# Transformer layers: RWKV and gMLP mixing, mixture of experts, SSD, attention

A Trainium2 kernel in Tile, and a series of changes to it. Each change is traced through the code, then its result is given.

The kernel runs three stages, `first`, `moe` and `second`, over 512 tokens held as eight feature tiles of [128, 512]. In `first`, `rms` sums the squares of the input tiles `xin` on TensorE, `ada_half` forms the first 16 modulation columns of `mod`, and `modulate` writes each normalised tile as an `xh`/`xl` pair of F32R parts that `mm3` multiplies with split weights. The RWKV and gMLP tasks are generators, and `Weave` fixes the order in which their instructions are written, under the `after` sets. Tile adds the semaphores and gives each tile a slot of its tag: `act` has eight slots per tag, and the scratch tiles made by `t` in pool `rt` have two. The eight `xin` tiles carry the name `xl`, so they share the tag of the low parts that `modulate` writes later.

## The inputs

The reference program's inputs, by name, type and shape:

~~~text
x: float32 [1, 512, 1024]
c: float32 [1, 1024]
ada_w: float32 [1, 1024, 6144]
ada_b: float32 [1, 6144]
norm1_g: float32 [1, 1024]
w_in: float32 [1, 1024, 2720]
gmlp_ln_w: float32 [1, 512]
gmlp_ln_b: float32 [1, 512]
gmlp_ws: float32 [1, 8, 128, 128]
gmlp_bs: float32 [1, 8, 128]
rwkv_mu: float32 [1, 1696]
rwkv_w0: float32 [1, 512]
rwkv_w2: float32 [1, 32, 512]
rwkv_a0: float32 [1, 512]
rwkv_a2: float32 [1, 32, 512]
rwkv_g2: float32 [1, 96, 512]
rwkv_k_k: float32 [1, 512]
rwkv_k_a: float32 [1, 512]
rwkv_r_k: float32 [1, 8, 64]
rwkv_gn_w: float32 [1, 512]
rwkv_gn_b: float32 [1, 512]
w_out: float32 [1, 1024, 1024]
norm2_g: float32 [1, 1024]
router_group_w: float32 [1, 1024, 4]
router_group_b: float32 [1, 4]
router_expert_w: float32 [1, 1024, 32]
router_expert_b: float32 [1, 32]
moe_w_gate: float32 [1, 32, 1024, 512]
moe_w_up: float32 [1, 32, 1024, 512]
moe_w_down: float32 [1, 32, 512, 1024]
final_norm_g: float32 [1024]
p_2: float32 [2, 1, 512, 256]
w_in_mix_2: float32 [1, 1024, 5648]
ssd_conv_w_2: float32 [1, 4, 1536]
ssd_conv_b_2: float32 [1, 1536]
ssd_dt_bias_2: float32 [1, 16]
ssd_a_log_2: float32 [1, 16]
ssd_d_2: float32 [1, 16]
ssd_norm_w_2: float32 [1, 1024]
sc_conv_w_2: float32 [1, 3, 1024]
w_out_mix_2: float32 [1, 2048, 1024]
w_qkv_2: float32 [1, 1024, 1536]
b_qkv_2: float32 [1, 1536]
attn_sinks_2: float32 [1, 16]
w_o_2: float32 [1, 1024, 1024]
b_o_2: float32 [1, 1024]
ln_mix_g_2: float32 [2, 1024]
ln_mix_b_2: float32 [2, 1024]
w_ffn_gate_2: float32 [2, 1024, 2816]
w_ffn_up_2: float32 [2, 1024, 2816]
w_ffn_down_2: float32 [2, 2816, 1024]
ln_ffn_g_2: float32 [2, 1024]
ln_ffn_b_2: float32 [2, 1024]
w_ple_2: float32 [2, 256, 1024]
w_ple_gate_2: float32 [2, 1024, 1024]
b_ple_gate_2: float32 [2, 1024]
~~~

## The kernel

This version passes the check below. Parts that the changes do not touch are left out, as marked.

~~~python
import math
from contextlib import ExitStack
from itertools import zip_longest
import numpy as np
import concourse.bass as bass
import concourse.tile as tile
from concourse import mybir
F32 = mybir.dt.float32
F32R = mybir.dt.float32r
BF16 = mybir.dt.bfloat16
I32 = mybir.dt.int32
U32 = mybir.dt.uint32
AF = mybir.ActivationFunctionType
OP = mybir.AluOpType
AX = mybir.AxisListType
PSUM = bass.MemoryType.PSUM
T = 512
WT = 1024
D = 1024
DC = D // 128
E05 = math.exp(-0.5)
ALPHA = 4.0 ** 0.25
PV = {}
_pv_n = 0
def _pv(name, cols):
    global _pv_n
    PV[name] = (_pv_n, cols)
    _pv_n += cols
# ... lines 29 to 36 left out
NPV = _pv_n
_zr = 1024
WIN_GROUPS = [np.arange(_zr + 1536, _zr + 1664), np.arange(_zr + 1568, _zr + 1696)]
# ... lines 40 to 43 left out
WIN_HEAD = [((0, 1), range(4)), ((2, 3), range(4)), ((4,), range(8)), ((0, 1), range(4, 8)), ((2, 3), range(4, 8))]
WOUT_A = 6
def k_split(n, kk=8):
    return [min(WT // n, kk - k) for k in range(0, kk, WT // n)]
def pack_cols(w, groups):
    out = []
    for g in groups:
        k = 0
        for kt in k_split(len(g), w.shape[0] // 128):
            out.append(w[k * 128:(k + kt) * 128][:, g].reshape(kt, 128, len(g)).transpose(1, 0, 2).reshape(128, -1))
            k += kt
    return np.concatenate(out, axis=1)
CONST = {}
# ... lines 57 to 92 left out
CONSTS = {n: _const_array(n) for n in ("c0", "c1", "c2", "c3")}
QPERM = np.concatenate([np.arange(64 * h, 64 * h + 64) for c_ in range(2) for i_ in range(4)
# ... lines 95 to 98 left out
    def pv(v):
        return np.asarray(v).reshape(-1, 128).T
# ... lines 101 to 148 left out
class Core:
    def __init__(self, tc, ctx, A):
        self.tc, self.nc, self.A, self.ctx = tc, tc.nc, A, ctx
        nc = self.nc
        pool = lambda **k: ctx.enter_context(tc.tile_pool(**k))
        self.cp = pool(name="cp", bufs=1)
        self.psx = None
        self.pvt = self.cp.tile([128, NPV], F32, name="pvt")
        nc.sync.dma_start(self.pvt, A["pv"])
        self.cst = {}
        self.const("c0", self.cp)
    def const(self, n, pool):
        self.cst[n] = pool.tile([128, CONSTS[n].shape[1]], F32, name="cst_" + n)
        self.nc.sync.dma_start(self.cst[n], self.A[n])
    def c(self, n):
        w, o, m = CONST[n]
        return self.cst[w][:, o:o + m]
    def pv(self, n, i=None):
        o, m = PV[n]
        return self.pvt[:, o:o + m] if i is None else self.pvt[:, o + i:o + i + 1]
    def open_x(self):
        self.xs = ExitStack()
        self.xp = self.xs.enter_context(self.tc.tile_pool(name="xp", bufs=1, side="right", reuse_waits="tile"))
        self.x = self.xp.tile([128, DC, T], F32, name="x")
    def close_x(self):
        self.xs.close()
    def banks(self, **n):
        if self.psx:
            self.psx.close()
        self.psx = ExitStack()
        self.ctx.push(self.psx)
        self.psp = {k: self.psx.enter_context(self.tc.tile_pool(name="ps_" + k, bufs=v, space=PSUM))
                    for k, v in n.items()}
    def weights(self, es, raw, hi, lo):
        self.raw, self.hip, self.lop = ([es.enter_context(self.tc.tile_pool(name=n, bufs=b, reuse_waits="tile"))]
                                        for n, b in (("raw", raw), ("hip", hi), ("lop", lo)))
    def mm(self):
        return self.psp["mm"].tile([128, T], F32, name="mm")
    def aux(self, tag="aux"):
        return self.psp[tag].tile([128, T], F32, name=tag)
    def wtile(self, pools, dt, name):
        return pools[0].tile([128, WT], dt, name=name)
    def load(self, src, kt, n):
        r = self.wtile(self.raw, F32, "raw")
        self.nc.sync.dma_start(r[:, :kt * n].rearrange("p (k n) -> p k n", k=kt), src)
        return r, kt, n
    def conv(self, r, kt, n):
        nc = self.nc
        m = kt * n
        hi, lo = self.wtile(self.hip, F32R, "whi"), self.wtile(self.lop, F32R, "wlo")
        nc.scalar.activation(hi[:, :m], r[:, :m], AF.Copy)
        nc.vector.tensor_tensor(lo[:, :m], r[:, :m], hi[:, :m], op=OP.subtract)
        return [(hi[:, i * n:(i + 1) * n], lo[:, i * n:(i + 1) * n]) for i in range(kt)]
    def prep(self, src, kt, n):
        return self.conv(*self.load(src, kt, n))
    def prep_cols(self, w, c0, n, k0=0, kn=None):
        kn = kn or w.shape[0] // 128
        per = WT // n
        out = []
        k = k0
        while k < k0 + kn:
            kt = min(per, k0 + kn - k)
            out += self.prep(w[k * 128:(k + kt) * 128, c0:c0 + n].rearrange("(k p) n -> p k n", p=128), kt, n)
            k += kt
        return out
    def mm3(self, ps, w, xh, xl, start, stop):
        nc = self.nc
        h, l = w
        nc.tensor.matmul(ps, h, xh, start=start, stop=False)
        nc.tensor.matmul(ps, h, xl, start=False, stop=False)
        nc.tensor.matmul(ps, l, xh, start=False, stop=stop)
    def split(self, src, xh, xl):
        self.nc.scalar.activation(xh, src, AF.Copy)
        self.nc.vector.tensor_tensor(xl, src, xh, op=OP.subtract)
    def linear(self, ws, x, evac, k_outer=False):
        n = ws[0][0].shape[1]
        nm = n // 128
        K = len(ws)
# ... lines 227 to 234 left out
        else:
            for m in range(nm):
# ... lines 237 to 239 left out
                evac(m, ps)
    def rsqrt(self, v, r0, tmp=None):
        nc = self.nc
        nc.scalar.activation(r0, v, AF.Abs_reciprocal_sqrt)
        if tmp is None:
            nc.vector.tensor_tensor(v, v, r0, op=OP.mult)
            nc.vector.scalar_tensor_tensor(v, v, -0.5, r0, op0=OP.mult, op1=OP.mult)
        else:
            nc.scalar.activation(tmp, r0, AF.Square)
            nc.vector.scalar_tensor_tensor(v, v, -0.5, tmp, op0=OP.mult, op1=OP.mult)
        nc.vector.scalar_tensor_tensor(r0, v, 1.5, r0, op0=OP.add, op1=OP.mult)
        return r0
class Weave:
    HOP = 0.15
    def __init__(self, tc):
        self.tc = tc
        self.now, self.done, self.tasks, self.beats, self.free = 0.0, set(), [], [], dict(v=0.0, a=0.0)
    def add(self, name, gen, after=(), pace=None, lead=0.0):
        self.tasks.append(dict(name=name, gen=gen, after=set(after), ready=None, pace=pace, lead=lead))
    def beat(self, gen, start, period):
        self.beats.append([start, period, gen])
    def then(self, ops):
        at = self.now
        for op in ops.split():
            at = max(at + self.HOP, self.free[op[0]]) + float(op[1:])
            self.free[op[0]] = at
        return at + self.HOP if ops else at
    def run(self, until=None):
        while any(t["name"] == until for t in self.tasks) if until else self.tasks:
            for b in self.beats:
                while b[0] <= self.now and b[2]:
# ... lines 271 to 273 left out
                    else:
                        self.then("v0.66")
            can = [t for t in self.tasks if t["after"] <= self.done]
            for t in can:
                if t["ready"] is None:
                    t["ready"] = self.now
            t = min(can, key=lambda t: t["ready"] - (t["lead"] if t["ready"] <= self.now else 0.0))
            self.now = max(self.now, t["ready"])
            r = next(t["gen"], None)
            if r is None:
                self.tasks.remove(t)
                self.done.add(t["name"])
# ... lines 286 to 290 left out
                if len(r) > 2:
                    self.then(r[2])
    def end(self):
        for b in self.beats:
            for _ in b[2] or ():
                pass
def rms(K, t, xs):
    nc, c = K.nc, K.c
    ss = K.aux()
    for k in range(DC):
        sq = t(k % 2)
        nc.scalar.activation(sq, xs[k], AF.Square)
        nc.tensor.matmul(ss, c("ones"), sq, start=(k == 0), stop=(k == DC - 1))
    v = t(2)
    nc.vector.tensor_scalar(v, ss, 1.0 / D, 1e-6, op0=OP.mult, op1=OP.add)
    return K.rsqrt(v, t(3), t(0))
def first(K, dbg):
    tc, nc, A = K.tc, K.nc, K.A
    K.banks(mm=2, aux=2, inv=1, ix=1, it=1, seq=1)
    es = ExitStack()
    K.weights(es, 3, 3, 3)
    pool = lambda **k: es.enter_context(tc.tile_pool(**k))
    act = pool(name="act", bufs=8)
    er = ExitStack()
    rw = er.enter_context(tc.tile_pool(name="rw", bufs=1))
    rw2 = er.enter_context(tc.tile_pool(name="rw2", bufs=3))
    rt_ = ExitStack()
    rt = rt_.enter_context(tc.tile_pool(name="rt", bufs=2))
    t = lambda n: rt.tile([128, T], F32, name="s_" + n, bufs=2)
    pvt = K.pvt
    K.const("c1", rw)
    c, pv = K.c, K.pv
    xin = []
    for h in range(2):
        for i in range(4):
            k = 4 * h + i
            xt = act.tile([128, T], F32, name="xl")
            nc.sync.dma_start(xt, A["xT"][128 * k:128 * k + 128, :])
            xin.append(xt)
    mod = K.cp.tile([128, 48], F32, name="mod")
    def ada_half(f):
        acc = rw.tile([128, 512], F32, name="acc")
        pr = K.aux("seq")
        for k in range(8):
            r1, r2 = t(("cs", "kk")[k % 2]), t(("sg", "a")[k % 2])
            for r, o in ((r1, 512 * f), (r2, 1024 + 512 * f)):
                nc.sync.dma_start(r, A["ada_w"][k * 128:(k + 1) * 128, o:o + 512])
            if k == 0:
                nc.vector.tensor_scalar(acc, r1, pv("c", 0), None, op0=OP.mult)
            else:
                nc.vector.scalar_tensor_tensor(acc, r1, pv("c", k), acc, op0=OP.mult, op1=OP.add)
            nc.tensor.matmul(pr[:1], pv("c", k), r2, start=(k == 0), stop=(k == 7))
            yield
        row = t("dm")
        nc.scalar.activation(row[:1], pr[:1], AF.Copy)
        pm = K.aux()
        for i in range(4):
            nc.tensor.matmul(pm[:, i:i + 1], acc[:, i * 128:(i + 1) * 128], c("ones")[:, :1], start=True, stop=True)
        for i in range(4):
            nc.tensor.matmul(pm[:, 4 + i:5 + i], row[:1, i * 128:(i + 1) * 128], c("ones")[:1, :1],
                             start=True, stop=True)
        nc.vector.tensor_tensor(mod[:, :16].rearrange("p (m f i) -> p m f i", m=2, f=2)[:, :, f],
                                pm[:, :8].rearrange("p (m i) -> p m i", m=2),
                                pv("ada_b")[:, :16].rearrange("p (m f i) -> p m f i", m=2, f=2)[:, :, f], op=OP.add)
    def ada_steps(c0, n):
        acc = rw.tile([128, n], F32, name="acc")
# ... lines 357 to 367 left out
        o = c0 // 128
        nc.vector.tensor_tensor(mod[:, o:o + m], ps[:, :m], pv("ada_b")[:, o:o + m], op=OP.add)
    h = []
    def modulate(f):
        G = K.cp.tile([128, 4], F32, name=f"nG{f}")
        nc.vector.scalar_tensor_tensor(G, mod[:, 8 + 4 * f:12 + 4 * f], 1.0, pv("norm1_g")[:, 4 * f:4 * f + 4],
                                       op0=OP.add, op1=OP.mult)
        for i in range(4):
            k = 4 * f + i
            x, sk = nt_(k % 2), mod[:, k:k + 1]
            nc.vector.scalar_tensor_tensor(x, xin[k], G[:, i:i + 1], rinv, op0=OP.mult, op1=OP.mult)
            xh = act.tile([128, T], F32R, name="xh")
            xl = act.tile([128, T], F32R, name="xl")
            nc.scalar.activation(xh, x, AF.Identity, bias=sk)
            nc.vector.scalar_tensor_tensor(xl, x, sk, xh, op0=OP.add, op1=OP.subtract)
            h.append((xh, xl))
    nt_ = lambda i: t(("bt", "dm", "kt", "e1")[i])
    rinv = rms(K, nt_, xin)
    for _ in ada_half(0):
        pass
    off = [0]
    for g in WIN_GROUPS:
        off.append(off[-1] + len(g) * 8)
    def win_head(i):
        return K.prep(A["w_in"][:, i * WT:(i + 1) * WT].rearrange("p (k n) -> p k n", k=8), 8, 128)
    def win(g):
        n = len(WIN_GROUPS[g])
        ws, o = [], off[g]
        for kt in k_split(n):
            ws += K.prep(A["w_in"][:, o:o + kt * n].rearrange("p (k n) -> p k n", k=kt), kt, n)
            o += kt * n
        return ws
    def wout(m):
        if m < 8:
            o = m * WOUT_A * 128
            return K.prep(A["w_out_a"][:, o:o + WOUT_A * 128].rearrange("p (k n) -> p k n", k=WOUT_A), WOUT_A, 128)
        m -= 8
        return K.prep(A["w_out_b"][m * 128:(m + 1) * 128, None, :], 1, 1024)
    groups = dict(v0=[14], v1=[15], u=[16, 17, 18, 19], **{f"L{j}": [3 * j + 2, 3 * j + 3, 3 * j + 4] for j in range(4)})
    todo = [lambda i=i: win_head(i) for i in range(5)] + [lambda g=g: win(g) for g in sum((groups[n] for n in DENSE), [])] + [lambda m=m: wout(m) for m in range(10)]
    made = []
    AHEAD = 2
    def take():
        while todo and len(made) < AHEAD + 1:
            made.append(todo.pop(0)())
        return made.pop(0)
    omm = rw.tile([128, 14], F32, name="omm")
    o = PV["mu_l0"][0]
    nc.vector.tensor_scalar(omm, pvt[:, o:o + 14], -1.0, 1.0, op0=OP.mult, op1=OP.add)
    oka = rw.tile([128, 4], F32, name="oka")
    nc.vector.tensor_scalar(oka, pv("k_a"), -1.0, 1.0, op0=OP.mult, op1=OP.add)
    def shift(ps, out, name, i):
        col = PV[name][0] + i
        nc.scalar.activation(out, ps, AF.Copy, scale=omm[:, col - o:col - o + 1])
        nc.vector.scalar_tensor_tensor(out[:, 1:], ps[:, :T - 1], pvt[:, col:col + 1], out[:, 1:],
                                       op0=OP.mult, op1=OP.add)
    wa2 = rw.tile([64, 512], F32, name="wa2")
    nc.gpsimd.dma_start(wa2, A["wa2"])
    g2 = rw.tile([128, 512], F32, name="g2")
    nc.gpsimd.memset(g2[:32], 0.0)
    nc.gpsimd.dma_start(g2[32:], A["g2"])
    lx = rw.tile([128, T], F32, name="lx")
    lg = rw.tile([128, T], F32, name="lg")
    heads = [K.mm(), K.mm(), K.aux("inv"), K.aux("ix"), K.aux("it")]
    def head(ms, f, tiles):
        for i in range(4):
            for m in ms:
                w = tiles[m][i] if m < 4 else tiles[m][4 * f + i]
                K.mm3(heads[m], w, *h[4 * f + i], start=(f + i == 0), stop=(f + i == 4))
                yield
# ... lines 438 to 456 left out
    Z = {}
    yT = {}
    keep = lambda n: rw2.tile([128, T], F32, name="q_" + n)
    for _ in head((2, 3, 4), 1, tiles):
        pass
    for m in range(3):
        Z[0, m] = rt.tile([128, T], F32, name="z_" + "rkv"[m])
        shift(heads[2 + m], Z[0, m], ("mu_r", "mu_k", "mu_v")[m], 0)
    def lin_pair(j):
        for m in range(3):
            ws = take()
            ps = K.mm()
            for k in range(8):
                K.mm3(ps, ws[k], *h[k], start=(k == 0), stop=(k == 7))
                if k < 7:
                    yield (0.64, "", "a0.95 v1.13") if k == 0 else (0.64, "")
            o = rt.tile([128, T], F32, name="z_" + "rkv"[m])
            shift(ps, o, ("mu_r", "mu_k", "mu_v")[m], j)
            Z[j, m] = o
            yield (0.64, "", "a0.57 v0.66") if m < 2 else (0.64, "a0.57 v0.66")
    c8 = lambda t: t.rearrange("p (c t) -> p c t", t=64)
    HS = (slice(0, 64), slice(64, 128))
    CC = [slice(i * 64, (i + 1) * 64) for i in range(8)]
    mb = lambda n, w=8: c(n)[:, None, :].to_broadcast([128, w, 64])
    ST = {}
    def prod(l, r, same=False, bank="aux"):
        ps = K.aux(bank)
        for cc in CC:
            for s in HS:
                nc.tensor.matmul(ps[s, cc], l[s, cc], r[s] if same else r[s, cc], start=True, stop=True)
        return ps
    def tok(src, o):
        ps = K.aux()
        for cc in CC:
            for s in HS:
                nc.tensor.matmul(ps[s, cc], src[s, cc], c("i64")[s], start=True, stop=True)
        nc.scalar.activation(o, ps, AF.Copy)
        return o
    def rwkv_a(j):
# ... lines 496 to 515 left out
        fc = rw2.tile([128, 8], F32, name="q_fc")
# ... lines 517 to 524 left out
        e1 = t("cs")
        nc.scalar.activation(e1, dm, AF.Exp, scale=-E05)
        nc.scalar.activation(dm, dm, AF.Exp, scale=E05)
        nc.scalar.activation(sg, sg, AF.Exp, scale=-E05)
        nc.scalar.activation(fc[:, :7], fc[:, :7], AF.Exp, scale=-E05)
        e1i, ep = dm, sg
        art = rw2.tile([128, 8, 2, 64], F32, name="q_art")
        nc.vector.tensor_tensor(kk, kk, ri, op=OP.mult)
        nc.vector.tensor_tensor(bt, kk, a, op=OP.mult)
        nc.vector.tensor_tensor(art[:, :, 1, :], c8(r), c8(e1), op=OP.mult)
        nc.vector.tensor_tensor(bt, bt, e1i, op=OP.mult)
        nc.vector.scalar_tensor_tensor(art[:, :, 0, :], c8(kk), -1.0, c8(ep), op0=OP.mult, op1=OP.mult)
        yield 0, "a1.8 a0.52 v0.66 v0.66 v0.6 v0.6 v0.6 v0.66 v0.66", "a1.8 a0.52 a0.52 a0.1"
        btt = tok(bt, keep("btt"))
        yield 1.28, "", "a0.5"
        nt = rw.tile([128, T], F32, name="s_nt", bufs=2)
        arb = keep("arb")
        def within(src, oa, orr):
            for hf in range(2):
                ps = K.aux()
                pq = ps.rearrange("p (c u t) -> p c u t", c=4, u=2)
                for ci in range(4):
                    ch = hf * 4 + ci
                    for s in HS:
                        nc.tensor.matmul(ps[s, ci * 128:(ci + 1) * 128], src[s, CC[ch]],
                                         art[s, ch].rearrange("p u t -> p (u t)"), start=True, stop=True)
                fs = slice(hf * 4, hf * 4 + 4)
                nc.vector.tensor_tensor(c8(oa)[:, fs, :], pq[:, :, 0, :], mb("mu64", 4), op=OP.mult)
                nc.vector.tensor_tensor(c8(orr)[:, fs, :], pq[:, :, 1, :], mb("mui64", 4), op=OP.mult)
                yield 1.1, "", "v0.34 v0.34"
        yield from within(bt, nt, arb)
        ST[j] = dict(nt=nt)
        nc.scalar.activation(a, a, AF.Identity, scale=pv("k_a", j), bias=oka[:, j:j + 1])
        k2 = a
        nc.vector.tensor_tensor(k2, k, a, op=OP.mult)
# ... lines 560 to 564 left out
        vt = tok(v, t("sg"))
        yield 1.28, "a0.7 v0.6 v0.6", "v0.66 a0.5"
        ktt = tok(kt, t("dm"))
        yield 1.28, "", "a0.5"
        aak, ark = t("cs"), t("e1")
        yield from within(kt, aak, ark)
        ps = K.aux()
        nc.tensor.matmul(ps, c("bd"), k2, start=True, stop=True)
        bon = keep("bon")
        nc.vector.tensor_tensor(bon, ps, v, op=OP.mult)
        yield 0.85, "", "v0.6"
        S = keep("S")
        nc.scalar.activation(S, prod(ktt, vt), AF.Copy)
        yield 1.28, "", "a0.5"
        U, y1 = keep("U"), rw2.tile([128, T], F32, name="q_y1", bufs=4)
        nc.scalar.activation(U, prod(aak, vt), AF.Copy)
        yield 1.28, "", "a0.5"
        nc.scalar.activation(y1, prod(vt, ark), AF.Copy)
        yield 1.28, "", "a0.5"
        ST[j].update(art=art, bon=bon, btt=btt, S=S, arb=arb, U=U, y1=y1, fc=fc)
    def part(t, sz, w):
        return t.rearrange("p (c b u s) -> p c b u s", c=8, u=2, s=sz)[:, :, :, w, :]
    def rwkv_inv(j):
        nt = ST[j]["nt"]
        X, XT = rw.tile([128, T], F32, name="s_X"), keep("XT")
        nc.vector.tensor_tensor(c8(XT), c8(nt), mb("lv1"), op=OP.mult)
        nc.vector.tensor_tensor(c8(XT), c8(XT), mb("i64"), op=OP.add)
        ps = prod(nt, c("i64"), same=True, bank="inv")
        nc.vector.tensor_tensor(c8(X), c8(ps), mb("lv1"), op=OP.mult)
        nc.vector.tensor_tensor(c8(X), c8(X), mb("i64"), op=OP.add)
        yield 1.28, "v0.6 v0.6"
        for sz in (2, 4, 8, 16, 32):
            P = rw.tile([128, T], F32, name="s_P")
            nc.vector.tensor_tensor(c8(P), c8(prod(nt, X, bank="inv")), mb(f"lv{sz}"), op=OP.mult)
            yield 1.28, "v0.6"
            if sz < 32:
                px = prod(XT, P, bank="ix")
                nc.vector.tensor_tensor(part(X, sz, 0), part(X, sz, 0), part(px, sz, 0), op=OP.add)
                yield 1.28, "", "v0.36"
            pt = prod(P, XT, bank="it")
            nc.vector.tensor_tensor(part(XT, sz, 1), part(XT, sz, 1), part(pt, sz, 1), op=OP.add)
            yield 1.28, "v0.36"
        ST[j]["XT"] = XT
    def rwkv_seq(j):
        q = ST[j]
        art, btt, S, U, XT, fc = q["art"], q["btt"], q["S"], q["U"], q["XT"], q["fc"]
        for ch in range(8):
            cc = CC[ch]
            if ch:
                pc = CC[ch - 1]
                ps = K.aux("seq")
                for s in HS:
                    nc.tensor.matmul(ps[s, :64], art[s, ch, 0, :], S[s, pc], start=True, stop=True)
                nc.vector.tensor_tensor(U[:, cc], ps[:, :64], U[:, cc], op=OP.add)
                yield 0.15, "v0.2"
            ps = K.aux("seq")
            for s in HS:
                nc.tensor.matmul(ps[s, :64], XT[s, cc], U[s, cc], start=True, stop=True)
            nc.scalar.activation(U[:, cc], ps[:, :64], AF.Copy)
            yield 0.15, "a0.3"
            if ch < 7:
                ps = K.aux("seq")
                for s in HS:
                    nc.tensor.matmul(ps[s, :64], btt[s, cc], U[s, cc], start=True, stop=True)
                if ch:
                    nc.vector.tensor_tensor(S[:, cc], S[:, cc], S[:, pc], op=OP.add)
                nc.vector.tensor_scalar(S[:, cc], S[:, cc], fc[:, ch:ch + 1], None, op0=OP.mult)
                nc.vector.scalar_tensor_tensor(S[:, cc], ps[:, :64], fc[:, ch:ch + 1], S[:, cc],
                                               op0=OP.mult, op1=OP.add)
                yield 0.15, "v0.2", "v0.3"
    def rwkv_out(j):
        q = ST[j]
        art, S, U, arb = q["art"], q["S"], q["U"], q["arb"]
        js = slice(j * 128, (j + 1) * 128)
        py = K.aux()
        for ch in range(8):
            cc = CC[ch]
            for s in HS:
                if ch:
                    nc.tensor.matmul(py[s, cc], S[s, CC[ch - 1]], art[s, ch, 1, :], start=True, stop=False)
                nc.tensor.matmul(py[s, cc], U[s, cc], arb[s, cc], start=(ch == 0), stop=True)
            if ch % 2:
                yield 0.64, ""
        y = q["y1"]
# ... lines 649 to 651 left out
        nc.vector.scalar_tensor_tensor(y, ps, -1.0 / 64, y, op0=OP.mult, op1=OP.add)
        yield 0.85, "v0.66 a0.52"
        sq = rw.tile([128, T], F32, name="o_sq")
        nc.scalar.activation(sq, y, AF.Square)
# ... lines 656 to 658 left out
        ri = K.rsqrt(sq, rw.tile([128, T], F32, name="o_ri"))
        yield 0.85, "v0.4 a1.8 v0.6 v0.66 v0.66"
        nc.vector.tensor_tensor(y, y, ri, op=OP.mult)
        nc.vector.tensor_scalar(y, y, pv("gn_w", j), pv("gn_b", j), op0=OP.mult, op1=OP.add)
# ... lines 663 to 667 left out
    def gmlp_v(q):
        wv = take()
        for b in range(4):
# ... lines 671 to 680 left out
            if q == 0:
                vn.append(rw.tile([128, 512], F32, name="vn", bufs=4))
# ... lines 683 to 686 left out
            st = rw2.tile([128, 6], F32, name="gst")
            nc.vector.bn_stats(st, v)
            ag = rw2.tile([128, 2], F32, name="gag")
            nc.vector.bn_aggr(ag, st)
            sd = rw2.tile([128, 1], F32, name="gsd")
            nc.vector.tensor_scalar(sd, ag[:, 1:2], 1e-5, None, op0=OP.add)
            rs = K.rsqrt(sd, rw2.tile([128, 1], F32, name="grs"))
            nc.vector.tensor_scalar(v, v, ag[:, 0:1], rs, op0=OP.subtract, op1=OP.mult)
    gm = []
    def gmlp_u():
        lnr = [t("dm"), t("e1")]
        r_ = A["ln_rows"]
        for i in range(2):
# ... lines 700 to 704 left out
        for i in range(2):
            w3 = wsT[i].rearrange("p (h t) -> p h t", t=128)
            nc.gpsimd.dma_start(w3, A["gmlp_wsT"][:, 4 * i:4 * i + 4, :])
            nc.vector.tensor_tensor(w3, w3, c("su")[:, None, :].to_broadcast([128, 4, 128]), op=OP.mult)
        bst = t("kt")
        bs_ = A["gmlp_bs"]
# ... lines 711 to 714 left out
        for m in range(4):
            ws = take()
            ps = K.mm()
            for k in range(8):
                K.mm3(ps, ws[k], *h[k], start=(k == 0), stop=(k == 7))
                yield (0.64, "", "a0.95 v1.13") if k == 0 else (0.64, "")
            u = t("bt")
            nc.scalar.activation(u, ps, AF.Gelu_apprx_tanh)
            pm = K.aux()
            for b in range(4):
                for s in range(2):
                    nc.tensor.matmul(pm[s * 64:(s + 1) * 64, b * 128:(b + 1) * 128],
                                     vn[b][:, (2 * m + s) * 64:(2 * m + s + 1) * 64],
                                     wsT[m // 2][:, (2 * (m % 2) + s) * 128:(2 * (m % 2) + s + 1) * 128],
                                     start=True, stop=True)
            g = t(("dm", "e1")[m // 2])
            nc.vector.tensor_tensor(g.rearrange("p (b t) -> p b t", b=4), pm.rearrange("p (b t) -> p b t", b=4),
                                    bst[:, None, m * 128:(m + 1) * 128].to_broadcast([128, 4, 128]), op=OP.add)
            nc.vector.tensor_tensor(g, g, u, op=OP.mult)
            gm.append(g)
            yield 0.43, "", "a0.6 v0.6 v0.6"
        for m in range(4):
            fin(m, gm[m])
    def fin(i, y):
        xh = act.tile([128, T], F32R, name="xh")
        xl = act.tile([128, T], F32R, name="xl")
        K.split(y, xh, xl)
        yT[i] = (xh, xl)
    def add_x(m, ps):
        nc.vector.scalar_tensor_tensor(K.x[:, m, :], ps, mod[:, 16 + m:17 + m], K.x[:, m, :], op0=OP.mult, op1=OP.add)
    def out_a():
        for m in range(8):
            ws = take()
            ps = K.mm()
            for k in range(WOUT_A):
                K.mm3(ps, ws[k], *yT[k], start=(k == 0), stop=(k == WOUT_A - 1))
                yield (0.64, "", "a0.95 v1.13") if k == 0 else (0.64, "")
            add_x(m, ps)
    w = Weave(tc)
    w.done.add("L0")
    for n in DENSE:
        after = [DENSE[i - 1] for i in [DENSE.index(n)] if i] + dict(L2=["A0"], L3=["A1"], u=["A3"]).get(n, [])
        gen = gmlp_u() if n == "u" else gmlp_v(int(n[1])) if n[0] == "v" else lin_pair(int(n[1]))
        w.add(n, gen, after, PACE[n])
    for j in range(4):
        w.add(f"A{j}", rwkv_a(j), [f"L{j}"] + [f"A{j - 2}", f"I{j - 2}"] * (j > 1) + [f"O{j - 3}"] * (j > 2), lead=LEAD["A"])
        w.add(f"I{j}", rwkv_inv(j), [f"A{j}"] + [f"I{j - 1}"] * (j > 0), lead=LEAD["I"])
        w.add(f"Q{j}", rwkv_seq(j), [f"I{j}"], lead=LEAD["Q"])
        w.add(f"O{j}", rwkv_out(j), [f"Q{j}"], lead=LEAD["O"])
    for i in range(8):
        w.beat(ada_steps(2048 + 512 * i, 512), 30 + 30 * i, 3)
    w.run("u")
    rt_.close()
    K.open_x()
    for k in range(DC):
        nc.sync.dma_start(K.x[:, k, :], A["xT"][128 * k:128 * k + 128, :])
    w.run("O1")
    fin(4, ST[0]["y1"])
    fin(5, ST[1]["y1"])
    w.add("out", out_a(), (), PACE["out"])
    w.run()
    w.end()
# ... lines 777 to 782 left out
    def square():
        nc.tensor.matmul(K.ss, c("ones"), sqs[0], start=(len(done) == 0), stop=(len(done) == 7))
        done.append(sqs.pop(0))
    done = []
    for m in range(8):
# ... lines 788 to 794 left out
        sqs.append(rw.tile([128, T], F32, name="o_sq" if m % 2 else "o_ri"))
        nc.scalar.activation(sqs[-1], K.x[:, m, :], AF.Square)
    square()
    square()
    K.mod = mod
    er.close()
    if dbg:
        dbg(K, locals())
    es.close()
DENSE = ["L1", "v0", "L2", "v1", "L3", "u"]
LEAD = dict(A=0.0, I=0.0, Q=15.5, O=16.8)
PACE = dict(L1=1.6, v0=0.91, L2=1.52, v1=3.16, L3=2.5, u=1.35, out=1.98)
BIG = 1.0e6
SLOTS = 2 * T
BLK = 96
MORE = 10
def moe(K, dbg):
    tc, nc, A = K.tc, K.nc, K.A
    c, pv, mod = K.c, K.pv, K.mod
    ET = mybir.EngineType
    K.mid = K.ctx.enter_context(tc.tile_pool(name="mid", bufs=1))
    es = ExitStack()
    K.weights(es, 6, 7, 7)
    pool = lambda **k: es.enter_context(tc.tile_pool(reuse_waits="tile", **k))
    mo = pool(name="mo", bufs=1)
    mo2 = pool(name="mo2", bufs=2)
    xsort = mo.tile([128, DC, SLOTS + BLK], F32, name="xsort")
# ... lines 822 to 825 left out
    rwt = mo.tile([128, DC, 36], F32, name="rwt")
    nc.gpsimd.dma_start(rwt, A["rw"].rearrange("(k p) n -> p k n", p=128))
    rbt = mo.tile([128, 1], F32, name="rbt")
    nc.gpsimd.dma_start(rbt[:36], A["rb"])
    one16, bef16 = mo.tile([128, 128], BF16, name="one16"), mo.tile([128, 128], BF16, name="bef16")
# ... lines 831 to 833 left out
    def weights(name, e):
        src = A["moe_" + name][e]
        if len(src.shape) == 3:
            src = src.rearrange("o k n -> (o k) n")
        src = src.rearrange("(p k) n -> p k n", p=128)
        kt = WT // src.shape[2]
        hs = []
        for k in range(0, src.shape[1], kt):
            hs += K.prep(src[:, k:k + kt, :], kt, src.shape[2])
        return hs
    raw0 = [K.load(gate0[:, k:k + 2, :], 2, 512) for k in range(0, 8, 2)]
    er = ExitStack()
    rt = er.enter_context(tc.tile_pool(name="rt", bufs=1, reuse_waits="tile"))
    h2 = rt.tile([128, DC, T], F32, name="h2")
    ps_l = K.mm()
    v = rt.tile([128, T], F32, name="n0")
    nc.vector.tensor_scalar(v, K.ss, 1.0 / D, 1e-6, op0=OP.mult, op1=OP.add)
    r = K.rsqrt(v, rt.tile([128, T], F32, name="n1"), rt.tile([128, T], F32, name="n2"))
    G = mo.tile([128, DC], F32, name="nG")
    nc.vector.scalar_tensor_tensor(G, mod[:, 32:40], 1.0, pv("norm2_g"), op0=OP.add, op1=OP.mult)
    for k in range(DC):
        hk = h2[:, k, :]
        nc.vector.scalar_tensor_tensor(hk, K.x[:, k, :], G[:, k:k + 1], r, op0=OP.mult, op1=OP.mult)
        nc.scalar.activation(hk, hk, AF.Identity, bias=mod[:, 24 + k:25 + k])
        nc.tensor.matmul(ps_l[:36], rwt[:, k, :], hk, start=(k == 0), stop=(k == DC - 1))
    LT = rt.tile([36, T], F32, name="LT")
    nc.scalar.activation(LT, ps_l[:36], AF.Identity, bias=rbt[:36])
    ps_l = K.mm()
    for b in range(4):
        nc.tensor.transpose(ps_l[:, b * 36:(b + 1) * 36], LT[:, b * 128:(b + 1) * 128], c("ident")[:36, :36])
    L = rt.tile([128, 4, 36], F32, name="L")
    nc.vector.tensor_copy(L.rearrange("p b n -> p (b n)"), ps_l[:, :144])
    for b in range(4):
        ht = rt.tile([128, D], F32, name="ht", bufs=2)
# ... lines 868 to 874 left out
    def sm(shape, dt=F32, p=None):
        n[0] += 1
        return (p or rt).tile([128] + shape, dt, name=f"r{n[0]}")
    V = nc.vector
    io = lambda name, m: c(name)[:, None, :].to_broadcast([128, 4, m])
    bc = lambda a, m: a[:, :, None].to_broadcast([128, 4, m])
    def first_max(x, m, iob):
        mx, eq, mn, oh = sm([4]), sm([4, m]), sm([4]), sm([4, m])
        V.tensor_reduce(mx, x, axis=AX.X, op=OP.max)
        V.tensor_tensor(eq, x, bc(mx, m), op=OP.is_equal)
        V.tensor_tensor(eq, eq, io(iob, m), op=OP.mult)
        V.tensor_reduce(mn, eq, axis=AX.X, op=OP.min)
        V.tensor_tensor(oh, io(iob, m), bc(mn, m), op=OP.is_equal)
        return mx, oh
# ... lines 889 to 911 left out
    E = [E2[:, 0], E2[:, 1]]
# ... lines 913 to 945 left out
    for i in range(2):
        B = sm([4, 8])
        V.tensor_tensor(B, c("io16")[:, None, :8].to_broadcast([128, 4, 8]), bc(pbf[:, i, :], 8), op=OP.is_equal)
        V.tensor_tensor(B, B, bc(c("tok"), 8), op=OP.mult)
        for b in range(4):
            R = rt.tile([128, 128], F32, name="R", bufs=3)
# ... lines 952 to 964 left out
    for i in range(2):
        for b in range(4):
            R = rt.tile([128, 128], F32, name="R", bufs=3)
            V.tensor_scalar(R[:, :BLK], c("io128")[:, :BLK], rank[:, i, b:b + 1], None, op0=OP.is_equal)
            B = rt.tile([128, 64], F32, name="B2", bufs=3)
# ... lines 970 to 972 left out
    def rows_of(ps, m, mk):
        f, yi, w = mk("f", [m]), mk("yi", [m], I32), mk("w", [m])
        f, yi, w, ps = f[:BLK], yi[:BLK], w[:BLK], ps[:BLK]
        V.tensor_scalar(f, ps[:, :m], 0.5, BIG, op0=OP.is_lt, op1=OP.mult)
        V.tensor_tensor(f, f, ps[:, :m], op=OP.add)
        V.tensor_scalar(yi, f, -1.0, None, op0=OP.add)
        V.tensor_copy(w, ps[:, m:2 * m])
        return yi, w
# ... lines 981 to 984 left out
    x0 = [mo.tile([128, DC, BLK], F32R, name=n_) for n_ in ("x0h", "x0l")]
# ... lines 986 to 1000 left out
    for i in range(2):
        p = rt.tile([128, 2, T], F32, name="p")
        nc.sync.dma_start(p, A["pT"][i].rearrange("(k p) t -> p k t", p=128))
        ph, pl = rt.tile([128, 2, T], F32R, name="ph"), rt.tile([128, 2, T], F32R, name="pl")
        K.split(p, ph, pl)
        wp = [K.prep(A["w_ple"][i][k * 128:(k + 1) * 128, None, :], 1, D)[0] for k in range(2)]
        for m in range(8):
# ... lines 1008 to 1011 left out
            o = rt.tile([128, T], F32, name="po", bufs=2)
# ... lines 1013 to 1025 left out
    E = E32
    er.close()
    wk = pool(name="wk", bufs=2)
    def lin(ps, xh, xl, ww, n0=0):
        for k in range(len(ww)):
            wh, wl = ww[k]
            wh, wl = wh[:, n0:n0 + 512], wl[:, n0:n0 + 512]
            nc.tensor.matmul(ps, xh[:, k, :], wh, start=(k == 0), stop=False)
            nc.tensor.matmul(ps, xl[:, k, :], wh, start=False, stop=False)
            nc.tensor.matmul(ps, xh[:, k, :], wl, start=False, stop=(k == len(ww) - 1))
    def gated(e, start, wg=None):
        if start is None:
            xh, xl = x0
        else:
            xh = wk.tile([128, DC, BLK], F32R, name="exh")
            xl = wk.tile([128, DC, BLK], F32R, name="exl")
# ... lines 1042 to 1044 left out
        g = wk.tile([BLK, 512], F32, name="eg")
# ... lines 1046 to 1049 left out
    def turned(g):
        gv = g.rearrange("p (f k) -> p k f", k=4)
        pt = K.aux()
        for k in range(4):
            nc.tensor.transpose(pt[:, k * BLK:(k + 1) * BLK], gv[:, k, :], c("ident")[:BLK, :BLK])
        hh = wk.tile([128, 4, BLK], F32R, name="ehh")
        hl = wk.tile([128, 4, BLK], F32R, name="ehl")
        K.split(pt[:, :4 * BLK].rearrange("p (k t) -> p k t", k=4), hh, hl)
        return hh, hl
    def down(e, hh, hl, yi, w):
        wd = weights("down", e)
        y = wk.tile([BLK, D], F32, name="ey")
        for q in range(2):
            pd = K.aux()[:BLK]
            lin(pd, hh, hl, wd, q * 512)
            nc.scalar.activation(y[:, q * 512:(q + 1) * 512], pd, AF.Copy, scale=w)
        nc.gpsimd.indirect_dma_start(out=yd, out_offset=bass.IndirectOffsetOnAxis(ap=yi, axis=0),
                                     in_=y, in_offset=None, bounds_check=2 * T - 1, oob_is_err=False)
    def overflow(total):
        eo = ExitStack()
        ov = eo.enter_context(tc.tile_pool(name="ov", bufs=1))
        om = lambda n, shape, dt=F32: ov.tile([128] + shape, dt, name="o_" + n)
# ... lines 1072 to 1102 left out
        for i in range(2):
            for b in range(4):
                R, B = om("R", [BLK]), om("B", [32])
# ... lines 1106 to 1146 left out
    K.r = K.xp.tile([128, T], F32, name="r3")
    for b in range(4):
# ... lines 1149 to 1151 left out
        for q in range(2):
# ... lines 1153 to 1160 left out
            sq = wk.tile([128, 4, 128], F32, name="eg")
# ... lines 1162 to 1164 left out
        v = wk.tile([128, 128], F32, name="cv")
# ... lines 1166 to 1168 left out
HALVES = (slice(0, T // 2), slice(T // 2, T))
class LayerNorm:
    def __init__(self, K, t):
        self.K, self.t = K, t
        self.s, self.q = t("s"), t("q")
        self.n = [0, 0]
    def add(self, x, half=None):
        nc = self.K.nc
        sl = slice(0, T) if half is None else HALVES[half]
        hs = (0, 1) if half is None else (half,)
        if self.n[hs[0]] == 0:
            nc.scalar.activation(self.s[:, sl], x[:, sl], AF.Copy)
            nc.scalar.activation(self.q[:, sl], x[:, sl], AF.Square)
        else:
            sq = self.t("sq")
            nc.scalar.activation(sq[:, sl], x[:, sl], AF.Square)
            nc.vector.tensor_tensor(self.s[:, sl], self.s[:, sl], x[:, sl], op=OP.add)
            nc.vector.tensor_tensor(self.q[:, sl], self.q[:, sl], sq[:, sl], op=OP.add)
        for h in hs:
            self.n[h] += 1
# ... lines 1189 to 1201 left out
    def apply(self, x, half, g, b, xh, xl):
        nc = self.K.nc
        sl = HALVES[half]
        x, xh, xl = x[:, sl], xh[:, sl], xl[:, sl]
        nc.vector.tensor_tensor(x, x, self.m, op=OP.subtract)
        nc.vector.tensor_tensor(x, x, self.r, op=OP.mult)
        nc.vector.tensor_scalar(x, x, g, b, op0=OP.mult, op1=OP.add)
        self.K.split(x, xh, xl)
def second(K, out, dbg=None):
# ... lines 1211 to 1214 left out
    rows = K.mid.tile([128, 304], F32, name="rows2")
# ... lines 1216 to 1219 left out
    act = es.enter_context(tc.tile_pool(name="act", bufs=16, reuse_waits="tile"))
    pair = lambda: (act.tile([128, T], F32R, name="xh"), act.tile([128, T], F32R, name="xl"))
    eb = ExitStack()
    fp = eb.enter_context(tc.tile_pool(name="fn", bufs=1, reuse_waits="tile"))
# ... lines 1224 to 1236 left out
    sp = eb.enter_context(tc.tile_pool(name="ssd", bufs=1, reuse_waits="tile"))
    sp2 = eb.enter_context(tc.tile_pool(name="ssd2", bufs=2, reuse_waits="tile"))
    t1 = lambda n, m=T: sp.tile([128, m], F32, name="s_" + n)
    t2 = lambda n, m=T: sp2.tile([128, m], F32, name="s2_" + n)
    def group(c0, n=256):
        return K.prep_cols(A["w_mix"], c0, n)
    xf, Bf, Cf = [None] * 8, [None] * 2, [None] * 2
    def ev_conv(m):
        def ev(i, ps):
            j = m + i
            o = sp.tile([128, T], F32, name=f"s_xbc{j}")
# ... lines 1248 to 1264 left out
    wdh, wdl = sp.tile([128, 128], F32R, name="wdh"), sp.tile([128, 128], F32R, name="wdl")
# ... lines 1266 to 1275 left out
    u = sp.tile([128, 4, 16], F32, name="d_u")
    V.tensor_tensor(u, ps[:, :64].rearrange("p (b h) -> p b h", b=4), dtb[:, None, :].to_broadcast([128, 4, 16]), op=OP.add)
    sm = lambda n: sp.tile([128, 4, 16], F32, name="d_" + n)
# ... lines 1279 to 1339 left out
    def ssd(b, g):
# ... lines 1341 to 1353 left out
        row = sp.tile([128, 8, 128], F32, name="s2_row")
        nc.scalar.dma_start(row, bass.AP(tensor=ard.tensor, offset=ard.offset + (b * 16 + g * 8) * 128,
                                         ap=[[0, 128], [128, 8], [1, 128]]))
        M = sp.tile([128, 8, 128], F32, name="s2_M")
# ... lines 1358 to 1425 left out
    lp = es.enter_context(tc.tile_pool(name="lp", bufs=1, reuse_waits="tile"))
    lp2 = es.enter_context(tc.tile_pool(name="lp2", bufs=2, reuse_waits="tile"))
    lt = lambda n: lp.tile([128, T], F32, name="l_" + n)
    lt2 = lambda n: lp2.tile([128, T], F32, name="l2_" + n)
    def cols(ws, m):
        return [(a[:, m * 128:(m + 1) * 128], b[:, m * 128:(m + 1) * 128]) for a, b in ws]
    def residual(ws, ys, m0, ln=None, scale=ALPHA, bias=None, k_outer=False):
        K.linear(ws, ys, lambda i, ps: add_to(m0 + i, ps, None, ln, scale, bias), k_outer)
    def add_to(m, ps, half, ln, scale, bias):
        sl = slice(0, T) if half is None else HALVES[half]
        x, ps = K.x[:, m, sl], ps[:, sl]
        if bias is not None:
            nc.scalar.activation(x, x, AF.Identity, scale=scale, bias=pv(bias, m))
            V.tensor_tensor(x, x, ps, op=OP.add)
        elif scale == 1.0:
            V.tensor_tensor(x, x, ps, op=OP.add)
        else:
            V.scalar_tensor_tensor(x, x, scale, ps, op0=OP.mult, op1=OP.add)
        if ln:
            ln.add(K.x[:, m, :], half)
    def residual_norm(wss, ys, m0, ln, g, b, i, scale=ALPHA, bias=None):
        ws = [cols(w, j) for w in wss for j in range(2)]
        xs = [pair() for _ in range(DC)]
# ... lines 1449 to 1457 left out
        return xs
    def linear_halves(ws, xs):
        ps = [K.mm() for _ in ws]
        for hs in HALVES:
            for k in range(DC):
                for p, w in zip(ps, ws):
                    K.mm3(p[:, hs], w[k], xs[k][0][:, hs], xs[k][1][:, hs], start=(k == 0), stop=(k == DC - 1))
        return ps
    def ffn_ple(i, xs, last):
        wg, wu, wd = A["w_ffn_gate"][i], A["w_ffn_up"][i], A["w_ffn_down"][i]
        ln = LayerNorm(K, lt)
# ... lines 1469 to 1473 left out
                def ev(j, ps):
                    pp[j] = ps
                def fin(j):
                    sg, h = lt2("sg"), lt2("h")
                    nc.scalar.activation(sg, pp["g", j], AF.Silu)
                    V.tensor_tensor(h, sg, pp["u", j], op=OP.mult)
                    hid.append(pair())
                    K.split(h, *hid[-1])
# ... lines 1482 to 1524 left out
    ap = eq.enter_context(tc.tile_pool(name="at", bufs=1, reuse_waits="tile"))
    ap2 = eq.enter_context(tc.tile_pool(name="at2", bufs=2, reuse_waits="tile"))
    K.const("c3", ap)
    K.banks(mm=2, sc=2, pt=2, po=2)
    q = ap.tile([128, DC, T], F32, name="q")
    kk = ap.tile([128, 2, T], F32, name="kk")
    vv = ap.tile([128, 4, 256], F32, name="vv")
# ... lines 1532 to 1545 left out
    def attend(kc, b):
# ... lines 1547 to 1551 left out
        for s in range(2):
            hs = slice(s * 64, s * 64 + 64)
            for i0 in (0, 2):
# ... lines 1555 to 1559 left out
                P = lt2("sg").rearrange("p (i n) -> p i n", i=2)
                m = ap2.tile([128, 2], F32, name="pm")
# ... lines 1562 to 1565 left out
                nm, es_, sm_ = (ap2.tile([128, 2], F32, name=n_) for n_ in ("pn", "pe", "ps"))
# ... lines 1567 to 1581 left out
                PT = lt2("h")
# ... lines 1583 to 1594 left out
    def queries(kc):
        for g in range(2):
            m0 = kc * 4 + 2 * g
            K.linear(K.prep_cols(A["w_qkv"], m0 * 128, 256), xs,
                     lambda m, ps: nc.scalar.activation(q[:, m0 + m, :], ps, AF.Identity, bias=pv("b_q", m0 + m)))
    os_ = []
    def attended(kc):
        for b in range(4):
            attend(kc, b)
        for m in range(4 * kc, 4 * kc + 4):
            os_.append(pair())
            K.split(q[:, m, :], *os_[-1])
# ... lines 1607 to 1620 left out
def model(tc, A, out):
    with ExitStack() as ctx:
        K = Core(tc, ctx, A)
        first(K, None)
        moe(K, None)
        second(K, out)
def kernel(**inputs):
# ... lines 1628 to 1631 left out
    for name, a in lay_out(inputs).items():
        arrays[f"in_{name}_dram"] = a
        A[name] = nc.dram_tensor(f"in_{name}_dram", a.shape, mybir.dt.from_np(a.dtype), kind="ExternalInput").ap()
    out = nc.dram_tensor("out_0_dram", (D, T), F32, kind="ExternalOutput").ap()
# ... lines 1636 to 1640 left out
~~~

## The check

Each version is built for the chip and then run in the instruction-level simulator with its race detector on. The run must end, and the outputs must be finite and agree with the reference within bounds. A version can fail by a data race (a PSUM bank conflict among them), a semaphore race, a deadlock, NaN or inf, wrong values, a read of memory that it has not written, or a refusal by the build. The simulator fills memory that was never written with NaN and refuses most reads of bytes that still belong to an earlier tile. Tile gives a tile its slot at its first write; tiles of one tag take their slots in the order in which the code first writes them, while other ready work may be reordered; a deadlock over slots is found when the kernel is built.

## Change 1, to the kernel above

This one passes the check and is taken as given; some later changes start from it.

~~~diff
--- before.py
+++ after.py
@@ -251,8 +251,7 @@
         return r0
 class Weave:
     HOP = 0.15
-    def __init__(self, tc):
-        self.tc = tc
+    def __init__(self):
         self.now, self.done, self.tasks, self.beats, self.free = 0.0, set(), [], [], dict(v=0.0, a=0.0)
     def add(self, name, gen, after=(), pace=None, lead=0.0):
         self.tasks.append(dict(name=name, gen=gen, after=set(after), ready=None, pace=pace, lead=lead))
@@ -582,7 +581,12 @@
         nc.scalar.activation(y1, prod(vt, ark), AF.Copy)
         yield 1.28, "", "a0.5"
         ST[j].update(art=art, bon=bon, btt=btt, S=S, arb=arb, U=U, y1=y1, fc=fc)
-    def part(t, sz, w):
+    def part(t, sz, w=None):
+        n = t.shape[1]
+        if w is None:
+            return t.rearrange("p (c b s) -> p c b s", c=8, s=sz)
+        if n == 64:
+            return t.rearrange("p (b u s) -> p b u s", u=2, s=sz)[:, :, w, :]
         return t.rearrange("p (c b u s) -> p c b u s", c=8, u=2, s=sz)[:, :, :, w, :]
     def rwkv_inv(j):
         nt = ST[j]["nt"]
@@ -593,17 +597,27 @@
         nc.vector.tensor_tensor(c8(X), c8(ps), mb("lv1"), op=OP.mult)
         nc.vector.tensor_tensor(c8(X), c8(X), mb("i64"), op=OP.add)
         yield 1.28, "v0.6 v0.6"
+        def halves(l, r, sz, w, bank):
+            ps = K.aux(bank)
+            rh = part(r, sz, w)
+            for ch in range(8):
+                for s in HS:
+                    nc.tensor.matmul(ps[s, ch * 32:(ch + 1) * 32], l[s, CC[ch]], rh[s, ch], start=True, stop=True)
+            return part(ps[:, :256], sz)
         for sz in (2, 4, 8, 16, 32):
             P = rw.tile([128, T], F32, name="s_P")
-            nc.vector.tensor_tensor(c8(P), c8(prod(nt, X, bank="inv")), mb(f"lv{sz}"), op=OP.mult)
-            yield 1.28, "v0.6"
+            ps = halves(nt, X, sz, 0, "inv")
+            nc.vector.tensor_tensor(P.rearrange("p (c b u s) -> p c b u s", c=8, u=2, s=sz),
+                                    ps[:, :, :, None, :].to_broadcast([128, 8, 32 // sz, 2, sz]),
+                                    c(f"lv{sz}").rearrange("p (b u s) -> p b u s", u=2, s=sz)[:, None].to_broadcast([128, 8, 32 // sz, 2, sz]), op=OP.mult)
+            yield 0.75, "v0.6"
             if sz < 32:
-                px = prod(XT, P, bank="ix")
-                nc.vector.tensor_tensor(part(X, sz, 0), part(X, sz, 0), part(px, sz, 0), op=OP.add)
-                yield 1.28, "", "v0.36"
-            pt = prod(P, XT, bank="it")
-            nc.vector.tensor_tensor(part(XT, sz, 1), part(XT, sz, 1), part(pt, sz, 1), op=OP.add)
-            yield 1.28, "v0.36"
+                px = halves(XT, P, sz, 0, "ix")
+                nc.vector.tensor_tensor(part(X, sz, 0), part(X, sz, 0), px, op=OP.add)
+                yield 0.75, "", "v0.36"
+            pt = halves(P, XT, sz, 1, "it")
+            nc.vector.tensor_tensor(part(XT, sz, 1), part(XT, sz, 1), pt, op=OP.add)
+            yield 0.75, "v0.36"
         ST[j]["XT"] = XT
     def rwkv_seq(j):
         q = ST[j]
@@ -750,7 +764,7 @@
                 K.mm3(ps, ws[k], *yT[k], start=(k == 0), stop=(k == WOUT_A - 1))
                 yield (0.64, "", "a0.95 v1.13") if k == 0 else (0.64, "")
             add_x(m, ps)
-    w = Weave(tc)
+    w = Weave()
     w.done.add("L0")
     for n in DENSE:
         after = [DENSE[i - 1] for i in [DENSE.index(n)] if i] + dict(L2=["A0"], L3=["A1"], u=["A3"]).get(n, [])
@@ -801,9 +815,9 @@
     if dbg:
         dbg(K, locals())
     es.close()
-DENSE = ["L1", "v0", "L2", "v1", "L3", "u"]
-LEAD = dict(A=0.0, I=0.0, Q=15.5, O=16.8)
-PACE = dict(L1=1.6, v0=0.91, L2=1.52, v1=3.16, L3=2.5, u=1.35, out=1.98)
+DENSE = ["L1", "L2", "v0", "L3", "v1", "u"]
+LEAD = dict(A=2.0, I=0.0, Q=6.0, O=0.0)
+PACE = dict(L1=2.0, L2=1.6, v0=2.0, L3=2.0, v1=1.6, u=1.4, out=0.8)
 BIG = 1.0e6
 SLOTS = 2 * T
 BLK = 96
~~~

## Change 2, on top of change 1

~~~diff
--- before.py
+++ after.py
@@ -293,7 +293,7 @@
         for b in self.beats:
             for _ in b[2] or ():
                 pass
-def rms(K, t, xs):
+def rms(K, t, xs, out):
     nc, c = K.nc, K.c
     ss = K.aux()
     for k in range(DC):
@@ -340,7 +340,7 @@
                 nc.vector.scalar_tensor_tensor(acc, r1, pv("c", k), acc, op0=OP.mult, op1=OP.add)
             nc.tensor.matmul(pr[:1], pv("c", k), r2, start=(k == 0), stop=(k == 7))
             yield
-        row = t("dm")
+        row = t("e1")
         nc.scalar.activation(row[:1], pr[:1], AF.Copy)
         pm = K.aux()
         for i in range(4):
@@ -373,15 +373,17 @@
                                        op0=OP.add, op1=OP.mult)
         for i in range(4):
             k = 4 * f + i
-            x, sk = nt_(k % 2), mod[:, k:k + 1]
-            nc.vector.scalar_tensor_tensor(x, xin[k], G[:, i:i + 1], rinv, op0=OP.mult, op1=OP.mult)
+            xn = nt_(k % 2)
+            if k % 2:
+                nc.scalar.activation(xn, xin[k], AF.Identity, scale=G[:, i:i + 1], bias=mod[:, k:k + 1])
+            else:
+                nc.vector.tensor_scalar(xn, xin[k], G[:, i:i + 1], mod[:, k:k + 1], op0=OP.mult, op1=OP.add)
             xh = act.tile([128, T], F32R, name="xh")
             xl = act.tile([128, T], F32R, name="xl")
-            nc.scalar.activation(xh, x, AF.Identity, bias=sk)
-            nc.vector.scalar_tensor_tensor(xl, x, sk, xh, op0=OP.add, op1=OP.subtract)
+            K.split(xn, xh, xl)
             h.append((xh, xl))
     nt_ = lambda i: t(("bt", "dm", "kt", "e1")[i])
-    rinv = rms(K, nt_, xin)
+    rms(K, nt_, xin, lambda k: xin[k])
     for _ in ada_half(0):
         pass
     off = [0]
~~~

The change gives `rms` a parameter `out`, makes `modulate` form `xn` from `xin[k]`, `G` and `mod` without `rinv`, and moves `row` to tag `e1`. Two things are to be checked: whether `xin[k]` holds the input already scaled by the reciprocal RMS when `modulate` reads it, and whether `row` can take an `e1` slot beside the tile that `rms` puts there.

`xin[k]` is filled by `nc.sync.dma_start(xt, A["xT"][128 * k:128 * k + 128, :])`, so it starts as the raw input. `rms` reads it in the square, ends with `return K.rsqrt(v, t(3), t(0))`, and names `out` only in its header. The call `rms(K, nt_, xin, lambda k: xin[k])` drops the returned tile. `modulate` then forms `xn` from `xin[k]`, `G` and `mod`, where the version it starts from also multiplied by `rinv`. The reciprocal RMS never enters `xn`: a token of mean square 1.44 gets a scaled part 1.2 times too large beside an unchanged shift.

Tag `e1` has two slots. `rms` takes one for `r0`, whose last access is the closing `scalar_tensor_tensor` of `rsqrt`. `row` takes the other, and its readers are four matmuls into `pm`. No wait closes there.

So the build completes and the numbers stay finite, but `h` is not normalised. `head`, `lin_pair` and `gmlp_u` multiply it by weights, `Gelu_apprx_tanh` bends it, and `add_x` adds the result to `K.x`. The output is wrong.

Verdict: it gives wrong values.

Result: the version gave wrong values.

~~~text
output 0 (1, 512, 1024): relative error 6.550e-02 (under 2e-2 is asked for); farthest at (0, 167, 364): 0.5761069059371948 for 1.9505236148834229
~~~

## Change 3, on top of change 1

~~~diff
--- before.py
+++ after.py
@@ -293,7 +293,7 @@
         for b in self.beats:
             for _ in b[2] or ():
                 pass
-def rms(K, t, xs):
+def rms(K, t, xs, out):
     nc, c = K.nc, K.c
     ss = K.aux()
     for k in range(DC):
@@ -302,7 +302,9 @@
         nc.tensor.matmul(ss, c("ones"), sq, start=(k == 0), stop=(k == DC - 1))
     v = t(2)
     nc.vector.tensor_scalar(v, ss, 1.0 / D, 1e-6, op0=OP.mult, op1=OP.add)
-    return K.rsqrt(v, t(3), t(0))
+    r = K.rsqrt(v, t(3), t(0))
+    for k in range(DC):
+        nc.vector.tensor_tensor(out(k), xs[k], r, op=OP.mult)
 def first(K, dbg):
     tc, nc, A = K.tc, K.nc, K.A
     K.banks(mm=2, aux=2, inv=1, ix=1, it=1, seq=1)
@@ -340,7 +342,7 @@
                 nc.vector.scalar_tensor_tensor(acc, r1, pv("c", k), acc, op0=OP.mult, op1=OP.add)
             nc.tensor.matmul(pr[:1], pv("c", k), r2, start=(k == 0), stop=(k == 7))
             yield
-        row = t("dm")
+        row = t("e1")
         nc.scalar.activation(row[:1], pr[:1], AF.Copy)
         pm = K.aux()
         for i in range(4):
@@ -373,15 +375,17 @@
                                        op0=OP.add, op1=OP.mult)
         for i in range(4):
             k = 4 * f + i
-            x, sk = nt_(k % 2), mod[:, k:k + 1]
-            nc.vector.scalar_tensor_tensor(x, xin[k], G[:, i:i + 1], rinv, op0=OP.mult, op1=OP.mult)
+            xn = nt_(k % 2)
+            if k % 2:
+                nc.scalar.activation(xn, xin[k], AF.Identity, scale=G[:, i:i + 1], bias=mod[:, k:k + 1])
+            else:
+                nc.vector.tensor_scalar(xn, xin[k], G[:, i:i + 1], mod[:, k:k + 1], op0=OP.mult, op1=OP.add)
             xh = act.tile([128, T], F32R, name="xh")
             xl = act.tile([128, T], F32R, name="xl")
-            nc.scalar.activation(xh, x, AF.Identity, bias=sk)
-            nc.vector.scalar_tensor_tensor(xl, x, sk, xh, op0=OP.add, op1=OP.subtract)
+            K.split(xn, xh, xl)
             h.append((xh, xl))
     nt_ = lambda i: t(("bt", "dm", "kt", "e1")[i])
-    rinv = rms(K, nt_, xin)
+    rms(K, nt_, xin, lambda k: xin[k])
     for _ in ada_half(0):
         pass
     off = [0]
~~~

The change makes `rms` write the normalised input back over `xin`, lets `modulate` apply only `G` and `mod` before `K.split`, and moves `row` to tag `e1`. Two things are to be checked: whether each in-place write of `xin[k]` falls after the square's read and before `modulate`'s read, and whether each new `xl` tile can take a slot of `act` that an `xin` tile has released.

The in-place `nc.vector.tensor_tensor(out(k), xs[k], r, op=OP.mult)` needs `r`, which comes from `v`, which comes from `ss`. `ss` closes at the eighth matmul, and each matmul reads a `sq` made from `xs[k]`. All eight squares have therefore read their tiles before `r` exists. `modulate` calls `nt_`, bound on the line just before the `rms` call, so its code follows the products, and Tile orders its read of `xin[k]` behind the write. The value is input times `r`, then times `G` plus `mod`, and `K.split` gives `xh` and `xn - xh`.

The eight `xin` tiles fill the eight `xl` slots of `act`. In `modulate`, `xn` is written from `xin[k]` into tag `bt` or `dm`, and needs no `xl` tile. The writer of the new `xl` reads `xn` and `xh` only. Thus `xin[k]` is released before tile k of `xl` is needed: k + 1 slots freed against k taken.

In `e1`, `r` ends at the eighth product and `row` has the second slot. Every wait is satisfied and the values agree.

Verdict: it passes the check.

Result: the version passed the check.

## Change 4, on top of change 3

~~~diff
--- before.py
+++ after.py
@@ -342,7 +342,7 @@
                 nc.vector.scalar_tensor_tensor(acc, r1, pv("c", k), acc, op0=OP.mult, op1=OP.add)
             nc.tensor.matmul(pr[:1], pv("c", k), r2, start=(k == 0), stop=(k == 7))
             yield
-        row = t("e1")
+        row = t("dm")
         nc.scalar.activation(row[:1], pr[:1], AF.Copy)
         pm = K.aux()
         for i in range(4):
~~~

The change moves `row` in `ada_half` from tag `e1` back to `dm`, a tag that `rms` and `modulate` also use. Two things are to be checked: whether the two `dm` slots suffice for `row`, the odd squares and the odd `xn` in the order written, and whether each `dm` tile's last reader can run without waiting for a later `dm` tile.

Tag `dm` has two slots. In `rms` the odd squares k = 1, 3, 5, 7 take four tiles in turn, and the matmul into `ss` that reads each one stands on the next line. `row` is taken after the last `yield` of `ada_half`, and its four matmuls into `pm` follow with no `yield` between. `modulate` has no `yield` either: an odd `xn` is written and then read twice by `K.split` in the same iteration. Wherever these calls stand, each of these `dm` tiles has its last reader in code before the next of them is first written, so two slots cover them.

The square's matmul needs `c("ones")` and `ss`. The matmuls of `row` need `c("ones")` and `pm`; `aux` has two slots, and `ss` is released by the `tensor_scalar` that writes `v`. The split of `xn` needs an `xh` slot, eight for eight tiles, and an `xl` slot, which `xin[k]` gives up once `xn` is written. No reader waits for a later `dm` tile, and `row` carries the same numbers under either tag.

Verdict: it passes the check.

Result: the version passed the check.
